# A change to a kernel

A Trainium2 kernel in Tile for eight cores. Each change is traced through the code before it is run; then its result is given, and at the end why.

## The inputs

From the reference program:

~~~python
D_MODEL = 2048
BATCH = 1
SEQ = 256
DEPTH = 2
PLE_DIM = 256
N_EVEN = (DEPTH + 1) // 2
N_ODD = DEPTH // 2
CHUNK = 64
CONV_W = 4
EPS = 1e-6
A_DK = 128
A_WIDTH = D_MODEL // 2
A_HEADS = A_WIDTH // A_DK
A_DV = A_WIDTH // A_HEADS
A_QK = A_HEADS * A_DK
B_WIDTH = D_MODEL // 2
B_BLOCK = 128
B_BLOCKS = B_WIDTH // B_BLOCK
LRU_C = 8.0
C_DK = 128
C_DV = 256
C_WIDTH = D_MODEL
C_HEADS = C_WIDTH // C_DV
C_QK = C_HEADS * C_DK
EVEN_IN = 2 * A_QK + 2 * A_WIDTH + 2 * B_WIDTH
EVEN_MIX = A_WIDTH + B_WIDTH
ODD_IN = 2 * C_QK + 3 * C_WIDTH + 2 * C_HEADS
ODD_MIX = C_WIDTH
kernel_name = "hybrid_hgrn2_rglru_mlstm_trunk"
~~~

The reference program's inputs, by name, type and shape, before any split over the cores:

~~~text
x: bfloat16 [1, 256, 2048]
p: bfloat16 [2, 1, 256, 256]
e_norm: bfloat16 [1, 2048]
e_w_in: bfloat16 [1, 2048, 6144]
a_lb_logits: bfloat16 [2, 1024]
a_norm: bfloat16 [1, 1024]
b_conv_w: bfloat16 [1, 4, 1024]
b_conv_b: bfloat16 [1, 1024]
b_w_r: bfloat16 [1, 8, 128, 128]
b_b_r: bfloat16 [1, 1024]
b_w_i: bfloat16 [1, 8, 128, 128]
b_b_i: bfloat16 [1, 1024]
b_lambda: bfloat16 [1, 1024]
e_w_out: bfloat16 [1, 2048, 2048]
o_norm: bfloat16 [1, 2048]
o_w_in: bfloat16 [1, 2048, 8208]
c_conv_w: bfloat16 [1, 4, 2048]
c_conv_b: bfloat16 [1, 2048]
c_b_i: bfloat16 [1, 8]
c_b_f: bfloat16 [1, 8]
c_norm: bfloat16 [1, 2048]
o_w_out: bfloat16 [1, 2048, 2048]
ple_w: bfloat16 [2, 256, 2048]
ple_norm: bfloat16 [2, 2048]
ple_gate_w: bfloat16 [2, 2048, 2048]
final_norm: bfloat16 [2048]
~~~

## The kernel

This version passes the check below.

~~~python
import math
import numpy as np
import ml_dtypes
import concourse.bass as bass
from concourse import mybir
from concourse.libnrt import PhysicalAddress, get_dma_mask_from_physical
BF = mybir.dt.bfloat16
F32 = mybir.dt.float32
F16 = mybir.dt.float16
AF = mybir.ActivationFunctionType
OP = mybir.AluOpType
EPS = 1e-6
GRP = [list(range(8))]
def input_shard_spec():
    a = ("core_a", "core_b", "hbm")
    b = ("hbm", "core_a", "core_b")
    return {
        "x": (None, None, "hbm"),
        "e_norm": (None, "hbm"),
        "e_w_in": (None, "hbm", None),
        "a_lb_logits": (None, a),
        "a_norm": (None, a),
        "b_conv_w": (None, None, a),
        "b_conv_b": (None, a),
        "b_w_r": (None, a, None, None),
        "b_b_r": (None, a),
        "b_w_i": (None, a, None, None),
        "b_b_i": (None, a),
        "b_lambda": (None, a),
        "e_w_out": (None, None, b),
        "o_norm": (None, b),
        "c_b_i": (None, a),
        "c_b_f": (None, a),
        "c_norm": (None, a),
        "o_w_out": (None, None, b),
        "ple_w": (None, None, b),
        "ple_norm": (None, b),
        "ple_gate_w": (None, None, b),
        "final_norm": (b,),
    }
def _consts():
    bf = ml_dtypes.bfloat16
    i = np.arange(128)
    ident = np.eye(128, dtype=np.float32)
    s, t = i[:, None], i[None, :]
    masks = [s == t]
    for n in (1, 2, 4, 8, 16, 32, 64):
        masks.append((s // (2 * n) == t // (2 * n)) & ((s // n) % 2 == 0) & ((t // n) % 2 == 1))
    masks = np.stack(masks, 1).astype(bf)
    upper = (s <= t).astype(np.float32)
    cb = np.concatenate([masks.reshape(128, 1024), upper.astype(bf), np.where(s <= t, 0.0, 1e30).astype(bf)], 1)
    return ident.astype(bf), cb
def kernel(tc, ins, outs):
    nc = tc.nc
    ident_np, cb_np = _consts()
    ident_d = nc.inline_tensor(ident_np, name="c_ident")
    cb_d = nc.inline_tensor(cb_np, name="c_masks")
    out = outs[0]
    pid = nc.sync.partition_id()
    pida = nc.scalar.partition_id()
    pidv = nc.vector.partition_id()
    V, S, G, T = nc.vector, nc.scalar, nc.gpsimd, nc.tensor
    par_v = pidv % 2
    oth_a = (pida + 1) % 2
    pair = pid // 2
    SYNC = mybir.DependencyInfo(mybir.DependencyClass.Sync, mybir.DependencyReason.DATA)
    with (
        tc.sbuf_pool(name="w", bufs=1) as wp,
        tc.sbuf_pool(name="a", bufs=1) as ap,
        tc.psum_pool(name="ps", bufs=1) as pp,
    ):
        cnt = [0]
        phase = {}
        def sb(shape, dt=F32, name=None, keep=False, tag=None):
            cnt[0] += 1
            nm = f"{name or 't'}_{cnt[0]}"
            if tag:
                return ap.tile(shape, dt, name=nm, tag=tag)
            if keep:
                return ap.tile(shape, dt, name=nm)
            size = math.prod(shape[1:]) * (4 if dt == F32 else 2)
            size = -(-size // 256) * 256
            j = phase.get(size, 0)
            phase[size] = j + 1
            return ap.tile(shape, dt, name=nm, tag=f"s{size}_{j}")
        def psum(bank, dt=F32):
            cnt[0] += 1
            return pp.tile([128, 512 if dt == F32 else 1024], dt, name=f"ps_{cnt[0]}", tag=f"b{bank}")
        def mm(o, l, r, st, sp):
            return T.matmul(o, l, r, start=st, stop=sp, skip_group_check=True)
        loads = []
        def load(dst, src, parts=1):
            n = dst.shape[1] // parts
            for i in range(parts):
                sl = slice(i * n, (i + 1) * n)
                d = nc.sync.dma_start(out=dst[:, sl], in_=src[:, sl])
                if len(loads) >= DEPTH:
                    tc.add_manual_dep(d.ins, loads[-DEPTH].ins.name, SYNC, reason="few loads ahead of an exchange")
                loads.append(d)
        def table(name):
            S.preload_act_table_set(name)
        DEPTH = 2
        LNEXP, TANH = "natural_log_exp_and_others", "exp_and_others"
        bR = lambda r: (r % 2) * 4 + r // 2
        ident = wp.tile([128, 128], BF, name="ident")
        nc.scalar.dma_start(out=ident[:], in_=ident_d[:, :])
        xn = wp.tile([128, 2, 1024], BF, name="xn", tag="xn")
        for h in range(2):
            nc.sync.dma_start(out=xn[:, h, :], in_=ins["x"][0, h * 128:(h + 1) * 128, :])
        rr = lambda n: n.rearrange("o (r c) -> (o r) c", c=128)
        rows_a = wp.tile([8, 128], BF, name="rows_a")
        rows_b = wp.tile([11, 128], BF, name="rows_b")
        rows_c = wp.tile([16, 128], BF, name="rows_c")
        nc.gpsimd.dma_start(out=rows_a[:, :], in_=rr(ins["e_norm"][:, :]))
        nc.gpsimd.dma_start(out=rows_b[0:2, :], in_=ins["a_lb_logits"][:, :])
        nc.gpsimd.dma_start(out=rows_b[2:3, :], in_=ins["a_norm"][:, :])
        nc.gpsimd.dma_start(out=rows_b[3:7, :], in_=ins["b_conv_w"][0])
        nc.gpsimd.dma_start(out=rows_b[7:8, :], in_=ins["b_conv_b"][:, :])
        nc.gpsimd.dma_start(out=rows_b[8:9, :], in_=ins["b_b_r"][:, :])
        nc.gpsimd.dma_start(out=rows_b[9:10, :], in_=ins["b_b_i"][:, :])
        nc.gpsimd.dma_start(out=rows_b[10:11, :], in_=ins["b_lambda"][:, :])
        rowt = wp.tile([1, 514], BF, name="rowt")
        ew = ins["e_w_in"][0].rearrange("(k p) c -> p k c", p=128)
        we = {}
        masks = wp.tile([128, 10, 128], BF, name="masks")
        wri = wp.tile([128, 2, 128], BF, name="wri")
        for nm, gi in (("f", 1), ("q", 0), ("xb", 4), ("i", 2), ("za", 3), ("zb", 5)):
            wi = len(we)
            if wi % 2 == 0:
                wpair = wp.tile([128, 2, 8, 256], BF, name=f"we_{wi}", tag=f"wr{wi // 2}")
            we[nm] = wpair[:, wi % 2, :, :]
            load(we[nm], ew[:, :, bass.ds(pair * 256 + gi * 1024, 256)], 2)
            if nm == "q":
                nc.sync.dma_start(out=wri[:, 0, :], in_=ins["b_w_r"][0, 0])
                nc.sync.dma_start(out=wri[:, 1, :], in_=ins["b_w_i"][0, 0])
            if nm == "xb":
                load(masks[:].rearrange("p l t -> p (l t)"), cb_d[:, :])
        xc_nat = wp.tile([128, 2, 256], BF, name="xc_nat")
        ple = wp.tile([128, 2, 2, 2, 256], BF, name="ple", tag="xn")
        pt_n, plw = ple[:, 0], ple[:, 1]
        load(pt_n, ins["p"].rearrange("d o (h p) c -> p (d o) h c", p=128))
        load(plw, ins["ple_w"].rearrange("d (k p) c -> p d k c", p=128))
        kp = lambda w: w.rearrange("(k p) c -> p k c", p=128)
        weo = wp.tile([128, 16, 256], BF, name="weo", tag="weo")
        load(weo[:], kp(ins["e_w_out"][0]), 4)
        nc.sync.dma_start(
            out=xc_nat[:],
            in_=ins["x"][0].rearrange("(h p) c -> p h c", p=128)[:, :, bass.ds(pair * 256, 256)],
        )
        par, oth = pid % 2, (pid + 1) % 2
        nc.sync.dma_start(out=rows_c[0:2, :], in_=rr(ins["o_norm"][:, :]))
        nc.sync.dma_start(out=rows_c[2:4, :], in_=rr(ins["c_norm"][:, :]))
        nc.sync.dma_start(out=rows_c[4:6, :], in_=rr(ins["ple_norm"][0:1, :]))
        nc.sync.dma_start(out=rows_c[6:10, :], in_=ins["c_conv_w"][0][:, bass.ds(pid * 128 + par * 1024, 128)])
        nc.sync.dma_start(out=rows_c[10:14, :], in_=ins["c_conv_w"][0][:, bass.ds(pid * 128 + oth * 1024, 128)])
        nc.sync.dma_start(out=rows_c[14:15, :], in_=ins["c_conv_b"][:, bass.ds(pid * 128 + par * 1024, 128)])
        nc.sync.dma_start(out=rows_c[15:16, :], in_=ins["c_conv_b"][:, bass.ds(pid * 128 + oth * 1024, 128)])
        nc.sync.dma_start(out=rowt[:, 0:256], in_=ins["ple_norm"][1:2, :])
        nc.sync.dma_start(out=rowt[:, 256:512], in_=ins["final_norm"][:].rearrange("(o c) -> o c", o=1))
        nc.sync.dma_start(out=rowt[:, 512:513], in_=ins["c_b_i"][:, :])
        nc.sync.dma_start(out=rowt[:, 513:514], in_=ins["c_b_f"][:, :])
        wg = [wp.tile([128, 16, 256], BF, name="wg0")]
        load(wg[0][:], kp(ins["ple_gate_w"][0]), 4)
        ow = kp(ins["o_w_in"][0])
        wkq = wp.tile([128, 16, 256], BF, name="wkq")
        load(wkq[:], ow[:, :, bass.ds(par * 1024 + pair * 256, 256)], 4)
        wv = wp.tile([128, 16, 272], BF, name="wv")
        wog = wp.tile([128, 16, 256], BF, name="wog")
        wz = wp.tile([128, 16, 256], BF, name="wz", tag="wr0")
        woo = wp.tile([128, 16, 256], BF, name="woo", tag="wr1")
        wg.append(wp.tile([128, 16, 256], BF, name="wg1", tag="wr2"))
        load(wv[:, :, 0:256], ow[:, :, bass.ds(pid * 256 + 2048, 256)], 4)
        load(wv[:, :, 256:272], ow[:, :, 8192:8208])
        load(wog[:], ow[:, :, bass.ds(pid * 256 + 4096, 256)], 4)
        load(wz[:], ow[:, :, bass.ds(pid * 256 + 6144, 256)], 4)
        load(woo[:], kp(ins["o_w_out"][0]), 4)
        load(wg[1][:], kp(ins["ple_gate_w"][1]), 4)
        ev_x = wp.tile([128, 2], F32, name="ev_x")
        ev_u = {nm: wp.tile([128, 256], F16, name=f"ev_u{nm}") for nm in we}
        ev_kq = wp.tile([128, 259], F16, name="ev_kq")
        ev_y = [wp.tile([128, 8, 2, 128], F16, name=f"ev_y{h}") for h in range(2)]
        ev_h1 = [wp.tile([128, 8, 2, 128], BF, name=f"ev_h1{h}") for h in range(2)]
        ev_h2 = [wp.tile([128, 8, 2, 128], BF, name=f"ev_h2{h}") for h in range(2)]
        ev_y2 = [wp.tile([128, 8, 2, 128], F16, name=f"ev_y2{h}") for h in range(2)]
        ev_h3 = [wp.tile([128, 8, 2, 128], BF, name=f"ev_h3{h}") for h in range(2)]
        ev_f = [wp.tile([128, 8, 258], BF, name=f"ev_f{h}") for h in range(2)]
        ev_ple = wp.tile([8, 512], F32, name="ev_ple")
        ev_ss = wp.tile([8, 256], F32, name="ev_ss")
        recvs = [ev_x, *ev_u.values(), ev_kq, *ev_y, *ev_h1, *ev_h2, *ev_y2, *ev_h3, *ev_f, ev_ple, ev_ss]
        order = tc.manual_schedule(
            engines={mybir.EngineType.PE, mybir.EngineType.Activation, mybir.EngineType.DVE})
        order.__enter__()
        V.memset(ev_kq[:, 0:3], 0.0)
        cctx = tc.collective(replica_groups=GRP, shared_outs=[r[:] for r in recvs], sems=len(recvs))
        cc = cctx.__enter__()
        slot = {r.name: cc.sems[i] for i, r in enumerate(recvs)}
        def gather(dst, src, pat):
            sem = slot[dst.name]
            inc = cc.remote_dma_broadcast_einops(dst[:], src, remote_sem=sem, repeat=pat)
            cc.wait_inc(sem, inc, acquire=[dst[:]])
        def swap(buf, dst, src):
            sem = slot[buf.name]
            for arm in tc.SwitchCoreId([mybir.EngineType.Pool], n=128):
                me = arm.pa.phys
                pa = PhysicalAddress.from_phys(me ^ 1)
                mask = get_dma_mask_from_physical(me, me ^ 1)
                cc.remote_dma(dst, src, remote_sem=sem, pid=pa.pnc, routing_id=pa.rid, dma_engine_mask=mask)
            cc.wait_inc(sem, bin(mask).count("1"), acquire=[buf[:]])
        table(LNEXP)
        ones_w = wp.tile([128, 512], BF, name="ones_w")
        V.memset(ones_w[:], 1.0)
        ones_bf = ones_w[:, 0:128]
        def warm(n, bank):
            t = psum(bank)
            for _ in range(n):
                mm(t[:], ones_bf, ones_w[:], True, True)
        ones_f = wp.tile([128, 128], F32, name="ones_f")
        V.memset(ones_f[:], 1.0)
        def const_col(val, p=128):
            t = wp.tile([p, 1], F32, name=f"cc{cnt[0]}")
            cnt[0] += 1
            V.memset(t[:], val)
            return t
        eps_c = const_col(EPS)
        eps4_c = const_col(4 * EPS)
        lnh_c = const_col(math.log(0.5))
        ln16_c = const_col(math.log(16.0))
        lnalpha = math.log(4.0 * math.sqrt(128.0))
        lna_c = const_col(2.0 * lnalpha + math.log(EPS))
        ssx = sb([128, 2], F32, "ssx")
        hT = sb([128, 8, 256], F16, "hT")
        sqj = sb([128, 1024], F16, "sqj")
        identf = wp.tile([128, 128], F32, name="identf")
        enc = wp.tile([128, 8], F32, name="enc")
        V.tensor_copy(identf[:], ident[:])
        for h in range(2):
            S.activation(sqj[:], xn[:, h, :], AF.Square, accum_out=ssx[:, h:h + 1])
        swap(ev_x, ev_x[:], ssx[:])
        warm(4, 0)
        tps = [psum(5, BF), psum(6, BF)]
        pca = psum(4, BF)
        for h in range(2):
            for j in range(8):
                T.transpose(tps[h][:, j * 128:(j + 1) * 128], xn[:, h, j * 128:(j + 1) * 128], ident[:])
            if h == 0:
                T.transpose(pca[:, 0:8], rows_a[:, :], ident[0:8, 0:8])
                V.tensor_scalar(out=enc[:], in0=pca[:, 0:8], scalar1=1.0 / 16, scalar2=None, op0=OP.mult)
        warm(2, 0)
        for h in range(2):
            V.tensor_tensor(
                out=hT[:, :, h * 128:(h + 1) * 128], in0=tps[h][:].rearrange("p (k t) -> p k t", k=8),
                in1=enc[:].unsqueeze(2).to_broadcast([128, 8, 128]), op=OP.mult)
        rsx = sb([128, 2], F32, "rsx")
        V.tensor_add(rsx[:], ssx[:], ev_x[:])
        S.activation(rsx[:], rsx[:], AF.Ln, scale=1.0 / 2048, bias=eps_c[:])
        S.activation(rsx[:], rsx[:], AF.Exp, scale=-0.5, bias=ln16_c[:])
        drs = sb([128, 2, 128], F32, "drs")
        for h in range(2):
            V.tensor_scalar(out=drs[:, h, :], in0=identf[:], scalar1=rsx[:, h:h + 1], scalar2=None, op0=OP.mult)
        def s1_mm(nm, p, a):
            for k in range(8):
                mm(p[:, a * 256:(a + 1) * 256], we[nm][:, k, a * 128:(a + 1) * 128], hT[:, k, :], k == 0, k == 7)
        def s1_send(nm, p):
            snd = sb([128, 256], F16, "snd")
            S.activation(snd[:], p[:, bass.ds(oth_a * 256, 256)], AF.Copy)
            swap(ev_u[nm], ev_u[nm][:], snd[:])
        def s1_sum(nm, p, out, tmp=None):
            us = out if tmp is None else tmp
            V.tensor_add(us, p[:, bass.ds(par_v * 256, 256)], ev_u[nm][:])
            V.tensor_mul(out, us, rsxb[:])
        f_ps = psum(0)
        s1_mm("f", f_ps, 0)
        s1_mm("f", f_ps, 1)
        s1_send("f", f_ps)
        pcb = psum(7, BF)
        T.transpose(pcb[:, 0:11], rows_b[:, :], ident[0:11, 0:11])
        rs_ps = psum(5)
        for h in range(2):
            mm(rs_ps[:, h * 128:(h + 1) * 128], ones_f[:], drs[:, h, :], True, True)
        rsxb = sb([128, 256], F32, "rsxb")
        S.activation(rsxb[:], rs_ps[:, 0:256], AF.Copy)
        pcol = wp.tile([128, 11], F32, name="pcol")
        V.tensor_copy(pcol[:], pcb[:, 0:11])
        col = lambda i: pcol[:, i:i + 1]
        prm = wp.tile([128, 16], F32, name="prm")
        S.activation(prm[:, 5:6], col(10), AF.Abs)
        S.activation(prm[:, 6:7], prm[:, 5:6], AF.Exp, scale=-1.0)
        S.activation(prm[:, 7:8], prm[:, 6:7], AF.Ln, bias=1.0)
        table(TANH)
        V.tensor_sub(prm[:, 0:1], col(0), col(1))
        S.activation(prm[:, 1:2], prm[:, 0:1], AF.Tanh, scale=0.5)
        V.tensor_scalar(out=prm[:, 8:9], in0=col(10), scalar1=-1.0, scalar2=0.0, op0=OP.mult, op1=OP.max)
        V.tensor_scalar(out=prm[:, 11:13], in0=pcol[:, 8:10], scalar1=0.5, scalar2=None, op0=OP.mult)
        V.tensor_scalar(out=prm[:, 13:14], in0=col(2), scalar1=0.5, scalar2=None, op0=OP.mult)
        hb_r, hb_i, anh = prm[:, 11:12], prm[:, 12:13], prm[:, 13:14]
        def mkdiag(cols, base, nm):
            d = wp.tile([128, 4, 128], BF, name=f"diag_{nm}")
            for j in range(4):
                V.tensor_scalar(out=d[:, j, :], in0=ident[:], scalar1=cols[:, base + j:base + j + 1], scalar2=None, op0=OP.mult)
            return d
        diag_b = mkdiag(pcol, 3, "b")
        V.tensor_add(prm[:, 8:9], prm[:, 8:9], prm[:, 7:8])
        V.tensor_scalar(out=prm[:, 9:10], in0=prm[:, 8:9], scalar1=4.0, scalar2=None, op0=OP.mult)
        V.tensor_scalar(out=prm[:, 10:11], in0=prm[:, 8:9], scalar1=-4.0, scalar2=None, op0=OP.mult)
        sp4, nsp4 = prm[:, 9:10], prm[:, 10:11]
        xbp = sb([128, 259], F16, "xbp")
        V.memset(xbp[:, 0:3], 0.0)
        def view(t, n):
            return t[:].rearrange("p (b two n) -> p b two n", two=2, n=n)
        def halves(i):
            n = 1 << i
            Fv = F[i][:].rearrange("p (b two) -> p b two", two=2)
            nb = 128 // n
            return n, nb, Fv, Fv[:, :, 0:1].to_broadcast([128, nb, n]), Fv[:, :, 1:2].to_broadcast([128, nb, n])
        def k_level(i):
            n, nb, Fv, bq, bk = halves(i)
            K.append(sb([128, 256], F16, "K"))
            S.activation(view(K[-1], n)[:, :, 1, :], view(K[i], n)[:, :, 1, :], AF.Copy)
            V.tensor_mul(view(K[-1], n)[:, :, 0, :], view(K[i], n)[:, :, 0, :], bk)
            F.append(sb([128, nb], F32, "F2"))
            V.tensor_mul(F[-1][:].unsqueeze(2), Fv[:, :, 0:1], Fv[:, :, 1:2])
        def q_level(i):
            n, nb, Fv, bq, bk = halves(i)
            Q.append(sb([128, 256], F16, "Q"))
            S.activation(view(Q[-1], n)[:, :, 0, :], view(Q[i], n)[:, :, 0, :], AF.Copy)
            V.tensor_mul(view(Q[-1], n)[:, :, 1, :], view(Q[i], n)[:, :, 1, :], bq)
        def score(l, q):
            for h in range(2):
                hs = slice(h * 128, (h + 1) * 128)
                mm(at_ps[h, l // 4][:, (l % 4) * 128:(l % 4 + 1) * 128], K[max(l - 1, 0)][:, hs], q[:, hs], True, True)
        q_ps = psum(1)
        s1_mm("q", q_ps, 0)
        s1_mm("q", q_ps, 1)
        uf = sb([128, 256], F32, "uf")
        s1_sum("f", f_ps, uf[:])
        thf = sb([128, 256], F32, "thf", tag="thA")
        S.activation(thf[:], uf[:], AF.Tanh, scale=0.5)
        s1_send("q", q_ps)
        V.tensor_scalar(out=prm[:, 2:3], in0=prm[:, 1:2], scalar1=-0.25, scalar2=0.25, op0=OP.mult, op1=OP.add)
        V.tensor_scalar(out=prm[:, 3:4], in0=prm[:, 1:2], scalar1=0.25, scalar2=0.75, op0=OP.mult, op1=OP.add)
        V.tensor_scalar(out=prm[:, 4:5], in0=prm[:, 1:2], scalar1=0.25, scalar2=-0.25, op0=OP.mult, op1=OP.add)
        c1, c0, nc1 = prm[:, 2:3], prm[:, 3:4], prm[:, 4:5]
        F = [sb([128, 256], F32, "fg")]
        K = [sb([128, 256], F16, "K0")]
        V.tensor_scalar(out=K[0][:], in0=thf[:], scalar1=nc1, scalar2=c1, op0=OP.mult, op1=OP.add)
        V.tensor_scalar(out=F[0][:], in0=thf[:], scalar1=c1, scalar2=c0, op0=OP.mult, op1=OP.add)
        k_level(0)
        k_level(1)
        x_ps = psum(2)
        s1_mm("xb", x_ps, 0)
        s1_mm("xb", x_ps, 1)
        uq = sb([128, 256], F32, "uq")
        s1_sum("q", q_ps, uq[:])
        thq = sb([128, 256], F32, "thq", tag="thB")
        S.activation(thq[:], uq[:], AF.Tanh, scale=0.5)
        s1_send("xb", x_ps)
        k_level(2)
        Q0 = sb([128, 256], F16, "Q0")
        V.scalar_tensor_tensor(out=Q0[:], in0=thq[:], scalar=1.0, in1=uq[:], op0=OP.add, op1=OP.mult)
        Q = [sb([128, 256], F16, "Q1")]
        V.tensor_mul(Q[0][:], Q0[:], F[0][:])
        at_ps = {(h, b): psum(4 + 2 * h + b) for h in range(2) for b in range(2)}
        q_level(0)
        k_level(3)
        q_level(1)
        v_ps = psum(3)
        v3 = v_ps[:].rearrange("p (h f) -> p h f", h=2)
        for h in range(2):
            for k in range(8):
                mm(v_ps[:, h * 256:(h + 1) * 256], hT[:, k, h * 128:(h + 1) * 128], we["i"][:, k, :], k == 0, k == 7)
        k_level(4)
        q_level(2)
        s1_sum("xb", x_ps, xbp[:, 3:259], sb([128, 256], F32, "uxb")[:])
        sndv = sb([128, 2, 128], F16, "snd")
        S.activation(sndv[:], v3[:, :, bass.ds(oth_a * 128, 128)], AF.Copy)
        swap(ev_u["i"], ev_u["i"][:], sndv[:].rearrange("p h f -> p (h f)"))
        k_level(5)
        q_level(3)
        k_level(6)
        q_level(4)
        q_level(5)
        za_ps = psum(0)
        s1_mm("za", za_ps, 0)
        cv_ps = psum(2)
        for j in range(4):
            mm(cv_ps[:, 0:256], diag_b[:, j, :], xbp[:, j:j + 256], j == 0, j == 3)
        xc = sb([128, 256], F16, "xc")
        S.activation(xc[:], cv_ps[:, 0:256], AF.Identity, bias=col(7))
        q_level(6)
        score(0, Q0)
        score(1, Q[0])
        score(2, Q[1])
        s1_mm("za", za_ps, 1)
        s1_send("za", za_ps)
        mm(cv_ps[:, 256:512], wri[:, 0, :], xc[:], True, True)
        mm(cv_ps[:, 0:256], wri[:, 1, :], xc[:], True, True)
        score(3, Q[2])
        score(4, Q[3])
        thr = sb([128, 256], F32, "thr")
        S.activation(thr[:], cv_ps[:, 256:512], AF.Tanh, scale=0.5, bias=hb_r)
        thi = sb([128, 256], F32, "thi")
        S.activation(thi[:], cv_ps[:, 0:256], AF.Tanh, scale=0.5, bias=hb_i)
        zb_ps = psum(1)
        s1_mm("zb", zb_ps, 0)
        score(5, Q[4])
        score(6, Q[5])
        aa = sb([128, 256], F32, "aa")
        S.activation(aa[:], thr[:], AF.Exp, scale=nsp4, bias=nsp4)
        thc = sb([128, 256], F32, "thc")
        S.activation(thc[:], thr[:], AF.Tanh, scale=sp4, bias=sp4)
        am = {}
        def masked(h, b):
            am[h, b] = sb([128, 4, 128], F16, "am")
            V.tensor_mul(am[h, b][:], at_ps[h, b][:].rearrange("p (l t) -> p l t", l=4), masks[:, 4 * b:4 * b + 4, :])
        vs = sb([128, 2, 128], F32, "vs")
        V.tensor_add(vs[:], v3[:, :, bass.ds(par_v * 128, 128)], ev_u["i"][:].rearrange("p (h f) -> p h f", h=2))
        v_bf = sb([128, 2, 128], F16, "v_bf")
        for h in range(2):
            V.tensor_scalar(out=v_bf[:, h, :], in0=vs[:, h, :], scalar1=rsx[:, h:h + 1], scalar2=None, op0=OP.mult)
        masked(0, 0)
        uza = sb([128, 256], F32, "uza")
        s1_sum("za", za_ps, uza[:])
        thza = sb([128, 256], F32, "thza", tag="thA")
        S.activation(thza[:], uza[:], AF.Tanh, scale=0.5)
        a2 = sb([128, 256], F32, "a2")
        S.activation(a2[:], aa[:], AF.Square)
        s1_mm("zb", zb_ps, 1)
        s1_send("zb", zb_ps)
        table(LNEXP)
        score(7, Q[6])
        o_ps = psum(3)
        mm(o_ps[:, 256:384], K[7][:, 0:128], Q[7][:, 128:256], True, True)
        mu = thc
        V.scalar_tensor_tensor(out=mu[:], in0=a2[:], scalar=1.0, in1=thc[:], op0=OP.add, op1=OP.mult)
        V.tensor_scalar(out=mu[:], in0=mu[:], scalar1=1e-18, scalar2=None, op0=OP.max)
        S.activation(mu[:], mu[:], AF.Ln)
        S.activation(mu[:], mu[:], AF.Exp, scale=0.5, bias=lnh_c[:])
        masked(0, 1)
        masked(1, 0)
        masked(1, 1)
        ax = sb([128, 128], F16, "ax")
        S.activation(ax[:], o_ps[:, 256:384], AF.Copy)
        for h in range(2):
            hs = slice(h * 128, (h + 1) * 128)
            for l in range(8):
                mm(o_ps[:, hs], v_bf[:, h, :], am[h, l // 4][:, l % 4, :], l == 0, (h == 0 and l == 7))
            if h == 1:
                mm(o_ps[:, hs], v_bf[:, 0, :], ax[:], False, True)
        uzb = sb([128, 256], F32, "uzb")
        s1_sum("zb", zb_ps, uzb[:])
        szb = sb([128, 256], F32, "szb", tag="thB")
        V.tensor_scalar(out=szb[:], in0=uzb[:], scalar1=-80.0, scalar2=None, op0=OP.max)
        S.activation(szb[:], szb[:], AF.Exp, scale=-1.0)
        S.activation(szb[:], szb[:], AF.Ln, bias=1.0)
        S.activation(szb[:], szb[:], AF.Exp, scale=-1.0)
        gx = sb([128, 256], F32, "gx")
        V.scalar_tensor_tensor(out=gx[:], in0=thi[:], scalar=1.0, in1=xc[:], op0=OP.add, op1=OP.mult)
        V.tensor_mul(gx[:], gx[:], mu[:])
        hh = sb([128, 256], F32, "hh")
        V.tensor_tensor_scan(hh[:], aa[:], gx[:], 0.0, OP.mult, OP.add)
        gza = sb([128, 256], F32, "gza")
        V.scalar_tensor_tensor(out=gza[:], in0=thza[:], scalar=1.0, in1=uza[:], op0=OP.add, op1=OP.mult)
        sqo = sb([128, 256], BF, "sqo")
        ms_ps = psum(0)
        rso = sb([128, 256], F32, "rso")
        S.activation(sqo[:], o_ps[:, 0:256], AF.Square)
        mm(ms_ps[:, 0:256], ones_bf, sqo[:], True, True)
        S.activation(rso[:], ms_ps[:, 0:256], AF.Ln, scale=1.0 / 128, bias=eps4_c[:])
        S.activation(rso[:], rso[:], AF.Exp, scale=-0.5)
        V.tensor_mul(hh[:], hh[:], uzb[:])
        V.tensor_mul(gza[:], o_ps[:, 0:256], gza[:])
        ysend = [sb([128, 2, 128], F16, "ysend") for _ in range(2)]
        for h in range(2):
            hs = slice(h * 128, (h + 1) * 128)
            V.tensor_mul(ysend[h][:, 1, :], hh[:, hs], szb[:, hs])
            V.scalar_tensor_tensor(out=ysend[h][:, 0, :], in0=gza[:, hs], scalar=anh, in1=rso[:, hs], op0=OP.mult, op1=OP.mult)
            gather(ev_y[h], ysend[h][:], "R p a t -> S p R a t")
        phase.clear()
        pcc = psum(4, BF)
        T.transpose(pcc[:, 0:16], rows_c[:, :], ident[0:16, 0:16])
        pc2 = wp.tile([128, 16], F32, name="pc2")
        V.tensor_copy(pc2[:], pcc[:, 0:16])
        rb = psum(5)
        T.matmul(rb[:, 0:512], ones_w[0:1, 0:128], rowt[:, 0:512], start=True, stop=True)
        rbc = wp.tile([128, 514], F32, name="rbc")
        S.activation(rbc[:, 0:512], rb[:, 0:512], AF.Copy)
        rb2 = psum(6)
        T.matmul(rb2[:, 0:2], ones_w[0:1, 0:128], rowt[:, 512:514], start=True, stop=True)
        V.tensor_copy(rbc[:, 512:514], rb2[:, 0:2])
        pn1_b, fn_b, cbi, cbf = rbc[:, 0:256], rbc[:, 256:512], rbc[:, 512:513], rbc[:, 513:514]
        prm2 = wp.tile([128, 8], F32, name="prm2")
        V.tensor_scalar(out=prm2[:, 0:2], in0=pc2[:, 4:6], scalar1=0.5, scalar2=None, op0=OP.mult)
        V.tensor_scalar(out=prm2[:, 2:4], in0=pc2[:, 2:4], scalar1=0.5, scalar2=None, op0=OP.mult)
        V.tensor_scalar(out=prm2[:, 4:6], in0=pc2[:, 14:16], scalar1=0.5, scalar2=None, op0=OP.mult)
        onorm = pc2[:, 0:2].unsqueeze(2).to_broadcast([128, 2, 128])
        xT = sb([128, 2, 2, 128], F32, "xT", keep=True)
        tpx = psum(7, BF)
        for c in range(2):
            for h in range(2):
                j = c * 2 + h
                T.transpose(tpx[:, j * 128:(j + 1) * 128], xc_nat[:, h, c * 128:(c + 1) * 128], ident[:])
        V.tensor_copy(xT[:], tpx[:, 0:512].rearrange("p (c h t) -> p c h t", c=2, h=2))
        pT = sb([128, 2, 2, 256], BF, "pT")
        tpp = psum(4, BF)
        for d in range(2):
            for k in range(2):
                for h in range(2):
                    j = (d * 2 + k) * 256 + h * 128
                    T.transpose(tpp[:, j:j + 128], pt_n[:, d, h, k * 128:(k + 1) * 128], ident[:])
        S.activation(pT[:], tpp[:, 0:1024].rearrange("p (d k t) -> p d k t", d=2, k=2), AF.Copy)
        pl = [sb([128, 2, 256], F32, "pl", keep=True) for _ in range(2)]
        ssrow = sb([1, 512], F32, "ssrow")
        for d in range(2):
            q_p = psum(5 + d)
            for a in range(2):
                for k in range(2):
                    if d == 0:
                        mm(q_p[:, a * 256:(a + 1) * 256], plw[:, 0, k, a * 128:(a + 1) * 128], pT[:, 0, k, :], k == 0, k == 1)
                    else:
                        mm(q_p[:, a * 256:(a + 1) * 256], pT[:, 1, k, a * 128:(a + 1) * 128], plw[:, 1, k, :], k == 0, k == 1)
            V.tensor_copy(pl[d][:], q_p[:].rearrange("p (a t) -> p a t", a=2))
            sq = sb([128, 2, 256], BF if d == 0 else F32, "sqp")
            r_p = psum(7 if d == 0 else 4)
            if d == 0:
                S.activation(sq[:], pl[d][:], AF.Square)
                for a in range(2):
                    mm(r_p[0:1, 0:256], ones_w[:, 0:1], sq[:, a, :], a == 0, a == 1)
            else:
                sc = sb([128, 2], F32, "sc")
                for a in range(2):
                    S.activation(sq[:, a, :], pl[d][:, a, :], AF.Square, accum_out=sc[:, a:a + 1])
                    mm(r_p[0:1, a * 128:(a + 1) * 128], sc[:, a:a + 1], identf[:], True, True)
            V.tensor_copy(ssrow[:, d * 256:(d + 1) * 256], r_p[0:1, 0:256])
        gather(ev_ple, ssrow[:], "R p f -> S (R p) f")
        h1 = [sb([128, 2, 128], F32, "h1", keep=True) for _ in range(2)]
        h1g = [sb([128, 2, 128], F32, "h1g") for _ in range(2)]
        h1b = [sb([128, 2, 128], BF, "h1b") for _ in range(2)]
        p2 = [psum(0), psum(1)]
        for h in range(2):
            for c in range(2):
                for k in range(16):
                    mm(p2[h][:, c * 128:(c + 1) * 128], weo[:, k, c * 128:(c + 1) * 128], ev_y[h][:, k % 8, k // 8, :], k == 0, k == 15)
            p3 = p2[h][:, 0:256].rearrange("p (c t) -> p c t", c=2)
            V.tensor_add(h1b[h][:], p3, xT[:, :, h, :])
            gather(ev_h1[h], h1b[h][:], "R p a t -> S p R a t")
        rs_p = psum(5)
        mm(rs_p[:, 0:256], ones_f[0:8, :], ev_ple[:, 0:256], True, True)
        rs0 = sb([128, 256], F32, "rs0")
        S.activation(rs0[:], rs_p[:, 0:256], AF.Ln, scale=1.0 / 2048, bias=eps_c[:])
        S.activation(rs0[:], rs0[:], AF.Exp, scale=-0.5)
        rs_c = psum(6)
        for h in range(2):
            mm(rs_c[:, h:h + 1], ev_ple[:, 256 + h * 128:256 + (h + 1) * 128], ones_f[0:8, 0:1], True, True)
        rs1 = sb([128, 2], F32, "rs1", keep=True)
        S.activation(rs1[:], rs_c[:, 0:2], AF.Ln, scale=1.0 / 2048, bias=eps_c[:])
        S.activation(rs1[:], rs1[:], AF.Exp, scale=-0.5)
        table(TANH)
        plg = sb([128, 2, 256], F32, "plg")
        for a in range(2):
            V.scalar_tensor_tensor(out=pl[0][:, a, :], in0=pl[0][:, a, :], scalar=prm2[:, a:a + 1], in1=rs0[:], op0=OP.mult, op1=OP.mult)
            V.tensor_scalar(out=plg[:, a, :], in0=pl[0][:, a, :], scalar1=pc2[:, a:a + 1], scalar2=None, op0=OP.mult)
        for h in range(2):
            V.tensor_add(h1[h][:], p2[h][:, 0:256].rearrange("p (c t) -> p c t", c=2), xT[:, :, h, :])
            V.tensor_tensor(out=h1g[h][:], in0=h1[h][:], in1=onorm, op=OP.mult)
        h2 = [sb([128, 2, 128], F32, "h2", keep=True) for _ in range(2)]
        h2b = [sb([128, 2, 128], BF, "h2b") for _ in range(2)]
        ss2_p = psum(4)
        p4 = [psum(2), psum(3)]
        sq2 = [sb([128, 2, 128], BF, "sq2") for _ in range(2)]
        for h in range(2):
            for c in range(2):
                for k in range(16):
                    mm(p4[h][:, c * 128:(c + 1) * 128], wg[0][:, 2 * bR(k // 2) + k % 2, c * 128:(c + 1) * 128], ev_h1[h][:, k // 2, k % 2, :], k == 0, k == 15)
        def ss_row(h):
            for c in range(2):
                mm(ss2_p[0:1, h * 128:(h + 1) * 128], ones_w[:, 0:1], sq2[h][:, c, :], c == 0, c == 1)
        for h in range(2):
            hs = slice(h * 128, (h + 1) * 128)
            th = sb([128, 2, 128], F32, "thg")
            S.activation(th[:], p4[h][:, 0:256].rearrange("p (c t) -> p c t", c=2), AF.Tanh, scale=0.5)
            tg = sb([128, 2, 128], F32, "tg")
            V.scalar_tensor_tensor(out=tg[:], in0=th[:], scalar=1.0, in1=plg[:, :, hs], op0=OP.add, op1=OP.mult)
            V.tensor_add(h2b[h][:], tg[:], h1g[h][:])
            gather(ev_h2[h], h2b[h][:], "R p a t -> S p R a t")
            V.scalar_tensor_tensor(out=h2[h][:], in0=th[:], scalar=1.0, in1=pl[0][:, :, hs], op0=OP.add, op1=OP.mult)
            V.tensor_add(h2[h][:], h2[h][:], h1[h][:])
            S.activation(sq2[h][:], h2[h][:], AF.Square)
            if h == 0:
                ss_row(0)
        phase.clear()
        kt = [(r, a, 2 * bR(r) + a) for r in range(8) for a in range(2)]
        def s4(w, c0_, c1_, o, h):
            for i, (r, a, k) in enumerate(kt):
                mm(o, w[:, k, c0_:c1_], ev_h2[h][:, r, a, :], i == 0, i == 15)
        kq_ps = psum(0)
        ss2 = sb([1, 256], F32, "ss2")
        warm(4, 1)
        for h in range(2):
            for a in range(2):
                s4(wkq, a * 128, (a + 1) * 128, kq_ps[:, a * 256 + h * 128:a * 256 + (h + 1) * 128], h)
                if h == 0 and a == 0:
                    ss_row(1)
                    V.tensor_copy(ss2[:], ss2_p[0:1, 0:256])
                    table(LNEXP)
                    gather(ev_ss, ss2[:], "R p f -> S (R p) f")
        diag_k = {0: mkdiag(pc2, 6, "own"), 1: mkdiag(pc2, 10, "recv")}
        for a in range(2):
            V.tensor_scalar(out=pl[1][:, a, :], in0=pl[1][:, a, :], scalar1=rs1[:, a:a + 1], scalar2=0.5, op0=OP.mult, op1=OP.mult)
            V.tensor_mul(pl[1][:, a, :], pl[1][:, a, :], pn1_b)
        rsb_p = psum(5)
        mm(rsb_p[:, 0:256], ones_f[0:8, :], ev_ss[:, :], True, True)
        for h in range(2):
            mm(rsb_p[:, 256 + h:257 + h], ev_ss[:, h * 128:(h + 1) * 128], ones_f[0:8, 0:1], True, True)
        rsb = sb([128, 258], F32, "rsb", keep=True)
        S.activation(rsb[:], rsb_p[:, 0:258], AF.Ln, scale=1.0 / 2048, bias=eps_c[:])
        S.activation(rsb[:], rsb[:], AF.Exp, scale=-0.5)
        rsc = lambda h: rsb[:, 256 + h:257 + h]
        kqs = sb([128, 256], F16, "kqs")
        kqo = sb([128, 259], F16, "kqo")
        V.memset(kqo[:, 0:3], 0.0)
        oth_v = (pidv + 1) % 2
        V.tensor_mul(kqs[:], kq_ps[:, bass.ds(oth_v * 256, 256)], rsb[:, 0:256])
        swap(ev_kq, ev_kq[:, 3:259], kqs[:])
        V.tensor_mul(kqo[:, 3:259], kq_ps[:, bass.ds(par_v * 256, 256)], rsb[:, 0:256])
        ublk = sb([128, 256], F32, "ublk")
        V.tensor_copy(ublk[:, 0:128], masks[:, 8, :])
        V.memset(ublk[:, 128:256], 1.0)
        mb = masks[:, 9, :]
        gcol = sb([128, 2, 2], F32, "gcol")
        vv = sb([128, 2, 256], F16, "vv")
        lib = sb([128, 2, 128], F32, "lib")
        kqc_ps = psum(0)
        kq = sb([128, 512], F16, "kq")
        def conv(s, src):
            for j in range(4):
                mm(kqc_ps[:, s * 256:(s + 1) * 256], diag_k[s][:, j, :], src[:, j:j + 256], j == 0, j == 3)
        def conv_out(s):
            t1 = sb([128, 256], F32, "t1")
            S.activation(t1[:], kqc_ps[:, s * 256:(s + 1) * 256], AF.Tanh, scale=0.5, bias=prm2[:, 4 + s:5 + s])
            t2 = sb([128, 256], F32, "t2")
            V.tensor_scalar(out=t2[:], in0=kqc_ps[:, s * 256:(s + 1) * 256], scalar1=pc2[:, 14 + s:15 + s], scalar2=None, op0=OP.add)
            dst = oth_v if s == 0 else par_v
            V.scalar_tensor_tensor(out=kq[:, bass.ds(dst * 256, 256)], in0=t1[:], scalar=1.0, in1=t2[:], op0=OP.add, op1=OP.mult)
        for h in range(2):
            p = psum(1 + h)
            for i, (r, a, k) in enumerate(kt):
                mm(p[:, 0:272], ev_h2[h][:, r, a, :], wv[:, k, :], i == 0, i == 15)
            V.tensor_scalar(out=gcol[:, 1, h:h + 1], in0=p[:, bass.ds(pidv + 264, 1)], scalar1=rsc(h), scalar2=cbf, op0=OP.mult, op1=OP.add)
            V.tensor_scalar(out=gcol[:, 0, h:h + 1], in0=p[:, bass.ds(pidv + 256, 1)], scalar1=rsc(h), scalar2=cbi, op0=OP.mult, op1=OP.add)
            V.tensor_scalar(out=lib[:, h, :], in0=ones_f[:], scalar1=gcol[:, 0, h:h + 1], scalar2=None, op0=OP.mult)
            if h == 0:
                S.activation(vv[:, h, :], p[:, 0:256], AF.Copy, scale=rsc(h))
            vlast = p
        lf = sb([128, 2], F32, "lf")
        S.activation(lf[:], gcol[:, 1, :], AF.Abs)
        S.activation(lf[:], lf[:], AF.Exp, scale=-1.0)
        S.activation(lf[:], lf[:], AF.Ln, bias=1.0)
        table(TANH)
        S.activation(vv[:, 1, :], vlast[:, 0:256], AF.Copy, scale=rsc(1))
        V.tensor_scalar(out=gcol[:, 1, :], in0=gcol[:, 1, :], scalar1=0.0, scalar2=None, op0=OP.min)
        V.tensor_sub(lf[:], gcol[:, 1, :], lf[:])
        lfb = sb([128, 2, 128], F32, "lfb")
        for h in range(2):
            V.tensor_scalar(out=lfb[:, h, :], in0=ones_f[:], scalar1=lf[:, h:h + 1], scalar2=None, op0=OP.mult)
        og_ps = psum(3)
        z_ps = psum(4)
        for h in range(2):
            s4(wog, 0, 128, og_ps[:, h * 128:(h + 1) * 128], h)
        conv(0, kqo)
        conv(1, ev_kq)
        B_ps = psum(6)
        mm(B_ps[:, 0:256], lfb[:, 0, :], ublk[:], True, False)
        mm(B_ps[:, 128:256], lfb[:, 1, :], ublk[:, 0:128], False, True)
        for h in range(2):
            mm(B_ps[:, 256 + h * 128:256 + (h + 1) * 128], lib[:, h, :], identf[:], True, True)
        Bc_ps = psum(7)
        mm(Bc_ps[:, 0:1], ublk[:, 0:128], lf[:, 0:1], True, True)
        mm(Bc_ps[:, 1:2], ones_f[:], lf[:, 0:1], True, False)
        mm(Bc_ps[:, 1:2], ublk[:, 0:128], lf[:, 1:2], False, True)
        conv_out(0)
        acol = sb([128, 2], F32, "acol")
        V.tensor_sub(acol[:], gcol[:, 0, :], Bc_ps[:, 0:2])
        B_r = sb([128, 256], F32, "B_r")
        V.tensor_copy(B_r[:], B_ps[:, 0:256])
        a_r = sb([128, 256], F32, "a_r")
        V.tensor_sub(a_r[:], B_ps[:, 256:512], B_r[:])
        M_r = sb([128, 256], F32, "M_r")
        V.tensor_tensor_scan(M_r[:], a_r[:], a_r[:], 0.0, OP.max, OP.max)
        w0 = sb([128, 256], F32, "w0")
        w1 = sb([128, 128], F32, "w1")
        V.scalar_tensor_tensor(out=w0[:, 0:128], in0=M_r[:, 0:128], scalar=acol[:, 0:1], in1=mb, op0=OP.subtract, op1=OP.max)
        V.tensor_scalar(out=w0[:, 128:256], in0=M_r[:, 128:256], scalar1=acol[:, 0:1], scalar2=0.0, op0=OP.subtract, op1=OP.max)
        V.scalar_tensor_tensor(out=w1[:], in0=M_r[:, 128:256], scalar=acol[:, 1:2], in1=mb, op0=OP.subtract, op1=OP.max)
        conv_out(1)
        S.activation(w0[:], w0[:], AF.Exp, scale=-1.0)
        S.activation(w1[:], w1[:], AF.Exp, scale=-1.0)
        for h in range(2):
            s4(wog, 128, 256, og_ps[:, 256 + h * 128:256 + (h + 1) * 128], h)
        sc_ps = psum(5)
        mm(sc_ps[:, 0:256], kq[:, 0:128], kq[:, 256:512], True, True)
        mm(sc_ps[:, 256:384], kq[:, 128:256], kq[:, 384:512], True, True)
        at0 = sb([128, 256], F16, "at0")
        at1 = sb([128, 128], F16, "at1")
        V.tensor_mul(at0[:], sc_ps[:, 0:256], w0[:])
        V.tensor_mul(at1[:], sc_ps[:, 256:384], w1[:])
        m_r = sb([128, 256], F32, "m_r")
        V.tensor_add(m_r[:], B_r[:], M_r[:])
        V.tensor_scalar(out=m_r[:], in0=m_r[:], scalar1=-24.0, scalar2=None, op0=OP.max)
        D0 = sb([128, 256], F32, "D0")
        S.activation(D0[:], m_r[:], AF.Exp, scale=-2.0, bias=lna_c[:])
        rsb2 = rsb[:, 0:256].unsqueeze(1).to_broadcast([128, 2, 256])
        os_ = sb([128, 2, 256], F32, "os")
        V.tensor_tensor(out=os_[:], in0=og_ps[:].rearrange("p (a t) -> p a t", a=2), in1=rsb2, op=OP.mult)
        S.activation(os_[:], os_[:], AF.Tanh, scale=0.5)
        table(LNEXP)
        for c in range(2):
            s4(wz, c * 128, (c + 1) * 128, z_ps[:, c * 256:c * 256 + 128], 0)
        num_ps = psum(6)
        den_ps = psum(7)
        for e in range(2):
            mm(num_ps[:, e * 256:(e + 1) * 256], vv[:, 0, e * 128:(e + 1) * 128], at0[:], True, False)
            mm(num_ps[:, e * 256 + 128:(e + 1) * 256], vv[:, 1, e * 128:(e + 1) * 128], at1[:], False, True)
        mm(den_ps[:, 0:256], ones_bf, at0[:], True, False)
        mm(den_ps[:, 128:256], ones_bf, at1[:], False, True)
        s4(wz, 0, 128, z_ps[:, 128:256], 1)
        for e in range(2):
            V.tensor_scalar(out=os_[:, e, :], in0=os_[:, e, :], scalar1=1.0, scalar2=prm2[:, 2 + e:3 + e], op0=OP.add, op1=OP.mult)
        sqn = sb([128, 2, 256], BF, "sqn")
        n3 = num_ps[:].rearrange("p (e t) -> p e t", e=2)
        z3 = z_ps[:].rearrange("p (e t) -> p e t", e=2)
        S.activation(sqn[:], n3, AF.Square, scale=1.0 / 16)
        for e in range(2):
            mm(den_ps[:, 256:512], ones_bf, sqn[:, e, :], e == 0, e == 1)
        s4(wz, 128, 256, z_ps[:, 384:512], 1)
        D = sb([128, 256], F32, "D")
        S.activation(D[:], den_ps[:, 0:256], AF.Square, scale=math.sqrt(EPS))
        zs = sb([128, 2, 256], F32, "zs")
        sz = sb([128, 2, 256], F32, "sz")
        gg = sb([128, 2, 256], F32, "gg")
        def z_in(h):
            hs = slice(h * 128, (h + 1) * 128)
            V.tensor_tensor(out=zs[:, :, hs], in0=z3[:, :, hs], in1=rsb[:, hs].unsqueeze(1).to_broadcast([128, 2, 128]), op=OP.mult)
            V.tensor_scalar(out=sz[:, :, hs], in0=zs[:, :, hs], scalar1=-80.0, scalar2=None, op0=OP.max)
        def z_sig(h):
            hs = slice(h * 128, (h + 1) * 128)
            S.activation(sz[:, :, hs], sz[:, :, hs], AF.Exp, scale=-1.0)
            S.activation(sz[:, :, hs], sz[:, :, hs], AF.Ln, bias=1.0)
            S.activation(sz[:, :, hs], sz[:, :, hs], AF.Exp, scale=-1.0)
        z_in(0)
        V.tensor_tensor(out=gg[:], in0=n3, in1=os_[:], op=OP.mult)
        V.tensor_max(D[:], D[:], D0[:])
        V.tensor_add(D[:], den_ps[:, 256:512], D[:])
        z_sig(0)
        S.activation(D[:], D[:], AF.Ln)
        S.activation(D[:], D[:], AF.Exp, scale=-0.5)
        y2s = [sb([128, 2, 128], F16, "y2s") for _ in range(2)]
        def y_out(h):
            hs = slice(h * 128, (h + 1) * 128)
            V.tensor_mul(gg[:, :, hs], gg[:, :, hs], zs[:, :, hs])
            V.tensor_tensor(out=gg[:, :, hs], in0=gg[:, :, hs], in1=D[:, hs].unsqueeze(1).to_broadcast([128, 2, 128]), op=OP.mult)
            V.tensor_mul(y2s[h][:], gg[:, :, hs], sz[:, :, hs])
            gather(ev_y2[h], y2s[h][:], "R p a t -> S p R a t")
        z_in(1)
        z_sig(1)
        y_out(0)
        y_out(1)
        table(TANH)
        warm(10, 0)
        phase.clear()
        h3 = [sb([128, 2, 128], F32, "h3", keep=True) for _ in range(2)]
        h3b = [sb([128, 2, 128], BF, "h3b") for _ in range(2)]
        h3n = [sb([128, 256], F32, "h3n", keep=True) for _ in range(2)]
        p5 = [psum(0), psum(1)]
        for h in range(2):
            p = p5[h]
            for c in range(2):
                for k in range(16):
                    mm(p[:, c * 128:(c + 1) * 128], woo[:, k, c * 128:(c + 1) * 128], ev_y2[h][:, k // 2, k % 2, :], k == 0, k == 15)
            p3 = p[:, 0:256].rearrange("p (c t) -> p c t", c=2)
            V.tensor_add(h3b[h][:], p3, h2[h][:])
            gather(ev_h3[h], h3b[h][:], "R p a t -> S p R a t")
            V.tensor_add(h3[h][:], p3, h2[h][:])
        for h in range(2):
            tp = psum(2 + h)
            for c in range(2):
                T.transpose(tp[:, c * 128:(c + 1) * 128], h3[h][:, c, :], identf[:])
            V.tensor_copy(h3n[h][:], tp[:, 0:256])
        for h in range(2):
            p = psum(4 + h)
            for i, (r, a, k) in enumerate(kt):
                mm(p[:, 0:256], ev_h3[h][:, r, a, :], wg[1][:, k, :], i == 0, i == 15)
            th = sb([128, 256], F32, "thg1")
            S.activation(th[:], p[:, 0:256], AF.Tanh, scale=0.5)
            h4 = sb([128, 256], F32, "h4")
            V.scalar_tensor_tensor(out=h4[:], in0=th[:], scalar=1.0, in1=pl[1][:, h, :], op0=OP.add, op1=OP.mult)
            V.tensor_add(h4[:], h4[:], h3n[h][:])
            fs = sb([128, 258], BF, "fs")
            V.tensor_mul(fs[:, 0:256], h4[:], fn_b)
            junk = sb([128, 256], BF, "junk")
            ssc = sb([128, 1], F32, "ssc")
            S.activation(junk[:], h4[:], AF.Square, accum_out=ssc[:])
            V.tensor_copy(fs[:, 256:257], ssc[:])
            V.tensor_sub(fs[:, 257:258], ssc[:], fs[:, 256:257])
            gather(ev_f[h], fs[:], "R p f -> S p R f")
        table(LNEXP)
        fin2 = wp.tile([128, 2, 8, 256], BF, name="fin2", tag="weo")
        for h in range(2):
            st = sb([128, 1], F32, "st")
            V.reduce_sum(st[:], ev_f[h][:, :, 256:258], mybir.AxisListType.XY)
            S.activation(st[:], st[:], AF.Ln, scale=1.0 / 2048, bias=eps_c[:])
            S.activation(st[:], st[:], AF.Exp, scale=-0.5)
            fin = fin2[:, h, :, :]
            V.tensor_scalar(
                out=fin.rearrange("p (e j) f -> p j e f", e=2), in0=ev_f[h][:, :, 0:256].rearrange("p (j e) f -> p j e f", e=2),
                scalar1=st[:], scalar2=None, op0=OP.mult)
            nc.sync.dma_start(out=out[0, h * 128:(h + 1) * 128, :], in_=fin.rearrange("p r f -> p (r f)"))
        cctx.__exit__(None, None, None)
        order.__exit__(None, None, None)
~~~

## The check

Each version is built for the chip and then run in the instruction-level simulator with its race detector on. The run must end, and the outputs must be finite and agree with the reference within bounds. A version can fail by a data race, a semaphore race, a deadlock, NaN or inf, wrong values, a read of memory that it has not written, or a refusal by the build. The simulator fills memory that was never written with NaN and refuses most reads of bytes that still belong to an earlier tile. Tile gives a tile its slot at its first write; tiles of one tag take their slots in the order in which the code first writes them, while other ready work may be reordered; a deadlock over slots is found when the kernel is built.

## Change 1, to the kernel above

~~~diff
--- before.py
+++ after.py
@@ -432,9 +432,7 @@
         mm(o_ps[:, 256:384], K[7][:, 0:128], Q[7][:, 128:256], True, True)
         mu = thc
         V.scalar_tensor_tensor(out=mu[:], in0=a2[:], scalar=1.0, in1=thc[:], op0=OP.add, op1=OP.mult)
-        V.tensor_scalar(out=mu[:], in0=mu[:], scalar1=1e-18, scalar2=None, op0=OP.max)
-        S.activation(mu[:], mu[:], AF.Ln)
-        S.activation(mu[:], mu[:], AF.Exp, scale=0.5, bias=lnh_c[:])
+        G.tensor_scalar(out=mu[:], in0=mu[:], scalar1=0.25, scalar2=0.5, op0=OP.mult, op1=OP.pow)
         masked(0, 1)
         masked(1, 0)
         masked(1, 1)
@@ -465,8 +463,8 @@
         rso = sb([128, 256], F32, "rso")
         S.activation(sqo[:], o_ps[:, 0:256], AF.Square)
         mm(ms_ps[:, 0:256], ones_bf, sqo[:], True, True)
-        S.activation(rso[:], ms_ps[:, 0:256], AF.Ln, scale=1.0 / 128, bias=eps4_c[:])
-        S.activation(rso[:], rso[:], AF.Exp, scale=-0.5)
+        G.tensor_scalar(out=rso[:], in0=ms_ps[:, 0:256], scalar1=512*EPS, scalar2=-0.5, op0=OP.add, op1=OP.pow)
+        V.tensor_scalar(out=rso[:], in0=rso[:], scalar1=math.sqrt(128.0), scalar2=None, op0=OP.mult)
         V.tensor_mul(hh[:], hh[:], uzb[:])
         V.tensor_mul(gza[:], o_ps[:, 0:256], gza[:])
         ysend = [sb([128, 2, 128], F16, "ysend") for _ in range(2)]
~~~

### Trace

1. The hunks, in order.
 - Hunk 1: three instructions on `mu` (alias of `thc`, SBUF, [128, 256] F32) go: a VectorE max with 1e-18, a ScalarE Ln, a ScalarE Exp with `lnh_c`. One `G.tensor_scalar` on `mu` in place comes in, (x * 0.25) pow 0.5, on GpSimd.
 - Hunk 2: the ScalarE Ln and Exp that turn `ms_ps` (tag b0, PSUM bank 0) into `rso` go. One `G.tensor_scalar` reads `ms_ps[:, 0:256]` and writes `rso[:]`, (x + 512*EPS) pow -0.5; a VectorE multiply by sqrt(128) follows.
 - No semaphore, pool tag or shape changes.

2. Hunk 1, operands. `thc = sb([128, 256], F32, "thc")` comes from `ap`, an SBUF pool, so `mu[:]` is SBUF for both input and output. GpSimd may read and write SBUF. The writer before it is `V.scalar_tensor_tensor(out=mu[:], in0=a2[:], scalar=1.0, in1=thc[:], ...)`; the reader after it is `V.tensor_mul(gx[:], gx[:], mu[:])`. Both are ordinary tile accesses, so the cross-engine order is tracked. Pool is not in the set given to `tc.manual_schedule`, but its dependences on `mu` still follow from the accesses. Order closes.

3. Hunk 1, arithmetic. The old chain gives exp(0.5*ln(max(mu,1e-18)) + ln 0.5) = 0.5*sqrt(mu). The new one gives sqrt(0.25*mu) = 0.5*sqrt(mu). Equal for mu above 1e-18.
 Can mu be negative, now that the floor is gone? mu = (aa^2 + 1) * tanh(sp4*thr + sp4). `prm[:, 8:9]` is max(-lambda, 0) + ln(1 + exp(-|lambda|)), a softplus and positive in exact terms. thr is a tanh, at least -1, so sp4*(thr+1) is at least zero up to rounding. At thr = -1 exactly the value is 0 and pow(0, 0.5) is 0. A tiny negative from rounding would need thr within a few ulp of -1, so NaN there is remote, though no line excludes it.

4. Hunk 1, in-place use across Q7 cores: each core owns its own 16 partitions, and the operation stays in its partition. The previous Pool work writes other buffers. Nothing crosses cores through `mu`.

5. Hunk 2, the input of the Pool instruction. `ms_ps = psum(0)`, and `psum` allocates from `pp`, opened as `tc.psum_pool(name="ps", bufs=1)`. So `ms_ps[:, 0:256]` is a PSUM operand. It is written by `mm(ms_ps[:, 0:256], ones_bf, sqo[:], True, True)`, a TensorE output that can only be in PSUM. The added line is `G.tensor_scalar(out=rso[:], in0=ms_ps[:, 0:256], ...)` with `G = nc.gpsimd`.
 Could G be some other engine, or Tile reroute it? The alias line reads `V, S, G, T = nc.vector, nc.scalar, nc.gpsimd, nc.tensor`, so the engine is named explicitly, and the choice of engine is open only for `nc.any`. Could the operand be copied to SBUF on the way? No line does that.
 The Trainium skill, PSUM page, states that GpSimd has neither a read nor a write path to PSUM, and that a GpSimd instruction with a PSUM operand is refused by the compiler back end's verifier. The operand is illegal for its engine, on every schedule and with any data.

6. Hunk 2, arithmetic, for completeness. ms is the sum of squares over 128. The old value is (ms/128 + 4*EPS)^-0.5; the new is (ms + 512*EPS)^-0.5 * sqrt(128), and 512*EPS/128 = 4*EPS. Equal. The base is positive, so no NaN. `rso` is written in full by Pool before the VectorE multiply reads it, so had the operand been legal, values would hold.

7. Side effects of the removals. `table(LNEXP)` before `score(7, Q[6])` still serves `szb`'s Exp and Ln, so the table set is still used. `lnh_c` and `eps4_c` become written but unread tiles; each keeps its own slot in `wp`, so they pass no slot to anything and cannot block one. Bank 0's next tile is `p2[0]`, whose first write must follow the release of `ms_ps` by its new reader; that is a forward dependence and makes no cycle.

8. Weighing. Hunk 1 is legal in memory and equal in value, with a remote rounding risk of NaN. Hunk 2's Pool read of PSUM bank 0 breaks a rule of the hardware, is independent of schedule and data, and is met while the kernel is built, before any value could be computed. The forecast is a build refusal over the GpSimd instruction with a PSUM input.

Verdict before the run: the build refuses it (chance of passing: 3 in 100).

### Result

The version was refused by the build.

~~~text
AssertionError: tensor_scalar on nc.gpsimd: op0=mult and op1=pow must each be one of bypass, add, subtract, mult, max, min, is_equal, is_gt, is_ge, is_le, is_lt, the Pool engine's TENSOR_SCALAR op set (neuron-cc: NCC_IXCG966 "Instruction engine check failed (Pool)"; a bit-vector op pair is a Vector-engine-only form there, NCC_IBIR766). not_equal and the bit-vector ops run on nc.vector.tensor_scalar; divide, pow, mod and abs_max on neither engine's tensor_scalar
~~~

## Why change 1 failed

Another version passed the same check. Against the failing version:

~~~diff
--- before.py
+++ after.py
@@ -58,9 +58,12 @@
     out = outs[0]
     pid = nc.sync.partition_id()
     pida = nc.scalar.partition_id()
+    pidt = nc.tensor.partition_id()
     pidv = nc.vector.partition_id()
     V, S, G, T = nc.vector, nc.scalar, nc.gpsimd, nc.tensor
     par_v = pidv % 2
+    par_a = pida % 2
+    par_t = pidt % 2
     oth_a = (pida + 1) % 2
     pair = pid // 2
     SYNC = mybir.DependencyInfo(mybir.DependencyClass.Sync, mybir.DependencyReason.DATA)
@@ -432,7 +435,9 @@
         mm(o_ps[:, 256:384], K[7][:, 0:128], Q[7][:, 128:256], True, True)
         mu = thc
         V.scalar_tensor_tensor(out=mu[:], in0=a2[:], scalar=1.0, in1=thc[:], op0=OP.add, op1=OP.mult)
-        G.tensor_scalar(out=mu[:], in0=mu[:], scalar1=0.25, scalar2=0.5, op0=OP.mult, op1=OP.pow)
+        V.tensor_scalar(out=mu[:], in0=mu[:], scalar1=1e-18, scalar2=None, op0=OP.max)
+        S.activation(mu[:], mu[:], AF.Ln)
+        S.activation(mu[:], mu[:], AF.Exp, scale=0.5, bias=lnh_c[:])
         masked(0, 1)
         masked(1, 0)
         masked(1, 1)
@@ -463,8 +468,8 @@
         rso = sb([128, 256], F32, "rso")
         S.activation(sqo[:], o_ps[:, 0:256], AF.Square)
         mm(ms_ps[:, 0:256], ones_bf, sqo[:], True, True)
-        G.tensor_scalar(out=rso[:], in0=ms_ps[:, 0:256], scalar1=512*EPS, scalar2=-0.5, op0=OP.add, op1=OP.pow)
-        V.tensor_scalar(out=rso[:], in0=rso[:], scalar1=math.sqrt(128.0), scalar2=None, op0=OP.mult)
+        S.activation(rso[:], ms_ps[:, 0:256], AF.Ln, scale=1.0 / 128, bias=eps4_c[:])
+        S.activation(rso[:], rso[:], AF.Exp, scale=-0.5)
         V.tensor_mul(hh[:], hh[:], uzb[:])
         V.tensor_mul(gza[:], o_ps[:, 0:256], gza[:])
         ysend = [sb([128, 2, 128], F16, "ysend") for _ in range(2)]
~~~

The rule that decides the case comes from the message: on `nc.gpsimd` both ops of a `tensor_scalar` must be in a short list (bypass, add, subtract, mult, max, min and the listed compares). The skill pages print no such list.

The message reports `op0=mult and op1=pow`. That pair occurs in one added line, `G.tensor_scalar(out=mu[:], in0=mu[:], scalar1=0.25, scalar2=0.5, op0=OP.mult, op1=OP.pow)`. The builder's assertion stops there on `pow`; `mult` is allowed. The code writes the `rso` line later, with `op0=OP.add, op1=OP.pow`. It breaks the same rule and was not reached.

That later line has another defect: its input `ms_ps` is PSUM, which the PSUM page says GpSimd cannot access. Its refusal was not run.

The repair's second hunk restores the VectorE max and the ScalarE Ln and Exp for `mu`; the third restores ScalarE Ln and Exp for `rso`. The second hunk removes the reported fault and the third the later one: the powers are computed as exp(0.5 ln x + ln 0.5) and exp(-0.5 ln x), and no Pool instruction or `pow` is left there. The first hunk adds `pidt`, `par_a` and `par_t`, which no printed line uses; it does not touch the refused lines. The message says `pow` runs on neither engine's `tensor_scalar`, so naming `V` instead of `G` would not have been enough.

On a chip. The build refuses this version, so no program exists and nothing reaches a chip.

The trace in hindsight. The outcome was reached by a wrong cause: the build stopped at the `mu` line for `pow`, not at the PSUM operand.

Steps 5 and 8 decided it. Step 8's "a build refusal over the GpSimd instruction with a PSUM input" is false: the message names mult and pow, the pair of `mu`, whose operands are SBUF. Step 6's "had the operand been legal, values would hold" is false: add with `pow` is outside the same op set. Steps 2 to 4 tested memory, order and arithmetic of the `mu` line but not its ops; step 3's "pow(0, 0.5) is 0" assumes an op that is refused.

Step 5's PSUM fault stands by the PSUM page, though not run; the passing version lacks it, since ScalarE reads `ms_ps`. The doubt about negative `mu` stays unsettled.

To carry over. When a change moves arithmetic to a `tensor_scalar` on GpSimd, check each op against the Pool op set, where `pow` is refused, as well as whether each operand lies in SBUF, and take the first offending line in code order.
